# A change to a kernel

A Trainium2 kernel in Tile. Each change is traced through the code before it is run; then its result is given, and at the end why.

## The inputs

From the reference program:

~~~python
D_MODEL = 1024
BATCH = 1
SEQ = 512
DEPTH = 1
HEAD_DIM = 64
NSA_HEADS = 8
NSA_KV_GROUPS = 2
NSA_HPG = NSA_HEADS // NSA_KV_GROUPS
NSA_WIDTH = NSA_HEADS * HEAD_DIM
NSA_KV_WIDTH = NSA_KV_GROUPS * HEAD_DIM
CMP_LEN = 32
CMP_STRIDE = 16
CMP_HIDDEN = 2 * HEAD_DIM
SLC_BLOCK = 64
SLC_TOPN = 16
WINDOW = 512
MOBA_HEADS = 8
MOBA_WIDTH = MOBA_HEADS * HEAD_DIM
MOBA_BLOCK = 256
MOBA_TOPK = 3
TOTAL_HEADS = NSA_HEADS + MOBA_HEADS
Q_CHUNK = 32
RMS_EPS = 1e-6
COL_WIDTHS = (NSA_WIDTH, 6 * NSA_KV_WIDTH, 3 * NSA_HEADS, NSA_WIDTH, 3 * MOBA_WIDTH, MOBA_WIDTH, 2 * D_MODEL)
IN_COLS = NSA_WIDTH + 6 * NSA_KV_WIDTH + 3 * NSA_HEADS + NSA_WIDTH + 3 * MOBA_WIDTH + MOBA_WIDTH + 2 * D_MODEL
kernel_name = 'hybrid_nsa_moba_gated_block'
_drawn_inputs = setup_inputs
def setup_inputs(seed: int = 0) -> dict:
    key = jax.random.key(seed)
    ks = jax.random.split(key, 13)
    def nrm(k, shape, s):
        return jax.random.normal(k, shape, jnp.float32) * s
    return {
        'x': nrm(ks[0], (BATCH, SEQ, D_MODEL), 1.0),
        'norm_pre': 1.0 + nrm(ks[1], (DEPTH, D_MODEL), 0.1),
        'w_in': nrm(ks[2], (DEPTH, D_MODEL, IN_COLS), D_MODEL ** -0.5),
        'cmp_pe_k': nrm(ks[3], (DEPTH, CMP_LEN, HEAD_DIM), 0.1),
        'cmp_w1_k': nrm(ks[4], (DEPTH, CMP_LEN, HEAD_DIM, CMP_HIDDEN), (CMP_LEN * HEAD_DIM) ** -0.5),
        'cmp_w2_k': nrm(ks[5], (DEPTH, CMP_HIDDEN, HEAD_DIM), CMP_HIDDEN ** -0.5),
        'cmp_pe_v': nrm(ks[6], (DEPTH, CMP_LEN, HEAD_DIM), 0.1),
        'cmp_w1_v': nrm(ks[7], (DEPTH, CMP_LEN, HEAD_DIM, CMP_HIDDEN), (CMP_LEN * HEAD_DIM) ** -0.5),
        'cmp_w2_v': nrm(ks[8], (DEPTH, CMP_HIDDEN, HEAD_DIM), CMP_HIDDEN ** -0.5),
        'w_branch_a': nrm(ks[9], (DEPTH, NSA_WIDTH, D_MODEL), NSA_WIDTH ** -0.5),
        'w_branch_b': nrm(ks[10], (DEPTH, MOBA_WIDTH, D_MODEL), MOBA_WIDTH ** -0.5),
        'w_o': nrm(ks[11], (DEPTH, D_MODEL, D_MODEL), D_MODEL ** -0.5),
        'norm_post': 1.0 + nrm(ks[12], (DEPTH, D_MODEL), 0.1),
    }
def setup_inputs(seed=0):
    import zlib
    import numpy as np
    out = dict(_drawn_inputs(seed))
    spreads = {}
    factors = {'cmp_pe_k': 8.0}
    for name, (base, spread) in spreads.items():
        noise = np.random.default_rng([zlib.crc32(name.encode()), seed]).standard_normal(out[name].shape)
        drawn = base * np.exp(spread * noise) if base else spread * noise
        out[name] = __import__('jax').numpy.asarray(drawn.astype(out[name].dtype))
    for name, factor in factors.items():
        out[name] = (out[name] * factor).astype(out[name].dtype)
    return out
~~~

## The kernel

This version passes the check below. Parts that the changes do not touch are left out, as marked.

~~~python
from contextlib import ExitStack
import numpy as np
import concourse.bass as bass
import concourse.tile as tile
from concourse import mybir
from concourse.masks import make_identity
from concourse._compat import with_exitstack
F32 = mybir.dt.float32
F32R = mybir.dt.float32r
AF = mybir.ActivationFunctionType
ALU = mybir.AluOpType
PSUM = bass.MemoryType.PSUM
T = 512
D = 1024
HD = 64
KT = D // 128
NT = T // 128
G, P = 2, 4
NB = 31
BIG = 1.0e30
EPS = 1e-6
C_QA, C_KC, C_KS, C_VS, C_KW, C_VW = 0, 512, 768, 896, 1024, 1152
C_ZA, C_QB, C_KB, C_VB, C_ZB, C_MG = 1304, 1816, 2328, 2840, 3352, 3864
SLOPES = [float(s) for s in (2.0 ** (-8.0 * np.arange(1, 17) / 16)).astype(np.float32)]
SL_A, SL_B = SLOPES[0::2], SLOPES[1::2]
PO = [0, 128, 384, 768]
TO = {0: 0, 2: 512, 3: 768, 1: 1024}
TQ0 = {0: 0, 1: 1, 2: 2, 3: 2}
@with_exitstack
def hybrid_block(ctx, tc, x, norm_pre, w_in, pe_k, w1_k, w2_k, pe_v, w1_v, w2_v,
# ... lines 31 to 33 left out
    norm_pre, norm_post = norm_pre[0], norm_post[0]
# ... lines 35 to 37 left out
    w2 = {"k": w2_k[0], "v": w2_v[0]}
    act, dve, pool, pe_eng = nc.scalar, nc.vector, nc.gpsimd, nc.tensor
    def enter(**kw):
        return ctx.enter_context(tc.tile_pool(**kw))
    const = enter(name="const", bufs=1)
    wraw = enter(name="wraw", bufs=2)
    wspl = enter(name="wspl", bufs=3)
    psum = enter(name="psum", bufs=2, space=PSUM)
    s4 = enter(name="s4", bufs=14)
    zp = enter(name="zp", bufs=4)
    small = enter(name="small", bufs=2)
    def ps(tag, name):
        return psum.tile([128, 512], F32, tag=tag, name=name)
    def s4tile(name):
        return s4.tile([128, 1024], F32R, tag="s4", name=name)
    mm = pe_eng.matmul
    def f(ap):
        return ap.bitcast(F32)
    def bc_row(v):
        return bass.AP(tensor=v.tensor, offset=v.offset, ap=[[0, 128], [1, D]])
    uh = const.tile([128, KT, T], F32R, name="uh")
    ul = const.tile([128, KT, T], F32R, name="ul")
    ident = const.tile([128, 128], F32, name="ident")
    make_identity(nc, ident)
    neghalf = const.tile([128, 1], F32, name="neghalf")
    pool.memset(neghalf, -0.5)
    def cols(c0, n):
        return w_in[:, c0:c0 + n].rearrange("(k p) c -> p k c", p=128)
    class Chunk:
        def __init__(self, name, load, pieces, gen):
            self.name, self.load, self.pieces, self.gen = name, load, pieces, gen
            self.raw, self.slots = None, {}
        def do_load(self):
            if self.raw is None:
                self.raw = wraw.tile([128, 2048], F32, tag="raw", name="raw_" + self.name)
                self.load(self.raw)
        def split_pieces(self, s):
            def get():
                if s not in self.slots:
                    self.slots[s] = wspl.tile([128, 4096 // 2], F32R, tag="ws", name=f"ws_{self.name}_{s}")
                return self.slots[s]
            res = []
            for fn in self.pieces(s):
                def go(fn=fn):
                    src, hi, lo = fn(self.raw, get())
                    act.activation(hi, src, AF.Copy)
                    dve.tensor_tensor(lo, src, f(hi), op=ALU.subtract)
                res.append(go)
            return res
    def std_pieces(s):
        def piece(k0):
            def fn(raw, slot):
                r = raw.rearrange("p (k c) -> p k c", k=8)[:, k0:k0 + 2, s * 128:(s + 1) * 128]
                v = slot.rearrange("p (h k c) -> p h k c", h=2, k=8)
                return r, v[:, 0, k0:k0 + 2], v[:, 1, k0:k0 + 2]
            return fn
        return [piece(k) for k in range(0, 8, 2)]
    def half_pieces(n):
        kk = 1024 // n
        def pieces(s):
            def piece(k):
                def fn(raw, slot):
                    r = raw.rearrange("p (k c) -> p k c", c=n)[:, s * kk + k]
                    v = slot.rearrange("p (h k c) -> p h k c", h=2, c=n)
                    return r, v[:, 0, k], v[:, 1, k]
                return fn
            return [piece(k) for k in range(kk)]
        return pieces
    def pair_pieces(s):
        def piece(k0):
            def fn(raw, slot):
                r = raw.rearrange("p (k g c) -> p k g c", k=8, g=2)[:, k0:k0 + 2, :, s * 64:(s + 1) * 64]
                v = slot.rearrange("p (h k g c) -> p h k g c", h=2, k=8, g=2)
                return r, v[:, 0, k0:k0 + 2], v[:, 1, k0:k0 + 2]
            return fn
        return [piece(k) for k in range(0, 8, 2)]
    def w1_pieces(s):
        def piece(k0):
            def fn(raw, slot):
                r = raw.rearrange("p (l e) -> p l e", l=16)[:, 8 * s + k0:8 * s + k0 + 2]
                v = slot.rearrange("p (l h e) -> p l h e", l=8, h=2)
                return r, v[:, k0:k0 + 2, 0], v[:, k0:k0 + 2, 1]
            return fn
        return [piece(k) for k in range(0, 8, 2)]
    def proj(slot, dst, kts=range(KT), rh=None, rl=None):
        rh, rl = rh or (lambda k: uh[:, k]), rl or (lambda k: ul[:, k])
        v = slot.rearrange("p (h k c) -> p h k c", h=2, k=8)
        kts = list(kts)
        for n, k in enumerate(kts):
            mm(dst, v[:, 0, k], rh(n), start=(n == 0), stop=False)
            mm(dst, v[:, 0, k], rl(n), start=False, stop=False)
            mm(dst, v[:, 1, k], rh(n), start=False, stop=(n == len(kts) - 1))
            yield 0.65
    def std_gen(name, evac):
        def gen(ch):
            for s in range(2):
                pt = ps("mm", f"mm_{name}_{s}")
                yield from proj(ch.slots[s], pt)
                evac(s, pt)
                yield "slot"
        return gen
    def load_std(c0):
        def load(raw):
            nc.sync.dma_start(raw.rearrange("p (k c) -> p k c", k=8), cols(c0, 256))
        return load
    def load_two(c0, c1):
        def load(raw):
            r = raw.rearrange("p (k g c) -> p k g c", k=8, g=2)
            nc.sync.dma_start(r[:, :, 0], cols(c0, 128))
            nc.sync.dma_start(r[:, :, 1], cols(c1, 128))
        return load
    qs, kst, klo, vst, zs, zpair = {}, {}, {}, {}, {}, {}
    def evac_q(name):
        def evac(pt):
            t = s4tile("q_" + name)
            qs[name] = t
            v = t.rearrange("p (s q) -> p s q", s=2)
            act.activation(v[0:64, 0], pt[0:64], AF.Copy, scale=-0.125)
            act.activation(v[64:128, 1], pt[64:128], AF.Copy, scale=-0.125)
            dve.scalar_tensor_tensor(v[64:128, 0], pt[0:64], -0.125, f(v[0:64, 0]),
                                     op0=ALU.mult, op1=ALU.subtract)
            dve.scalar_tensor_tensor(v[0:64, 1], pt[64:128], -0.125, f(v[64:128, 1]),
                                     op0=ALU.mult, op1=ALU.subtract)
        return evac
    def evac_k(name):
        def evac(pt):
            t = s4tile("k_" + name)
            l = small.tile([128, T], F32R, tag="klo", bufs=4, name="klo_" + name)
            kst[name], klo[name] = t, l
            v = t.rearrange("p (s q) -> p s q", s=2)
            act.activation(v[0:64, 0], pt[0:64], AF.Copy)
            act.activation(v[64:128, 1], pt[64:128], AF.Copy)
            dve.tensor_tensor(l[0:64], pt[0:64], f(v[0:64, 0]), op=ALU.subtract)
            dve.tensor_tensor(l[64:128], pt[64:128], f(v[64:128, 1]), op=ALU.subtract)
            dve.tensor_copy(v[64:128, 0], v[0:64, 0])
            dve.tensor_copy(v[0:64, 1], v[64:128, 1])
        return evac
    def evac_z(idx):
        def evac(pt):
            sg = small.tile([128, T], F32, tag="ev", name=f"sg_{idx}")
            act.activation(sg, pt, AF.Tanh, scale=0.5)
            if idx % 2 == 0:
                zpair[0] = zp.tile([128, 1024], F32, tag="z", name=f"z_{idx}")
            z = zpair[0][:, (idx % 2) * 512:(idx % 2) * 512 + 512]
            zs[idx] = z
            dve.scalar_tensor_tensor(z, sg, 1.0, pt, op0=ALU.add, op1=ALU.mult)
        return evac
    def run(g):
        for _ in g:
            pass
    k2T = {}
    def evac_c(kv):
        def evac(pt):
            t = early.tile([128, 2, 256], F32, name="k2T_" + kv)
            k2T[kv] = t
            v = pt.rearrange("p (t r) -> p t r", r=2)
            act.activation(t[0:64, 0], v[0:64, :, 0], AF.Copy)
            dve.tensor_copy(t[64:128, 0], v[0:64, :, 1])
            act.activation(t[0:64, 1], v[64:128, :, 0], AF.Copy)
            dve.tensor_copy(t[64:128, 1], v[64:128, :, 1])
        return evac
    def w1_gen(kv):
        def gen(ch):
            bh, bl = blk[kv]
            pt = ps("mm", "mm_w1_" + kv)
            for s in range(2):
                v = ch.slots[s].rearrange("p (l e) -> p l e", l=8)
                for l in range(8):
                    lp = 8 * s + l
                    mm(pt[:62, 0:256], bh[:, lp], v[:, l], start=(lp == 0), stop=False)
                    mm(pt[:62, 0:256], bl[:, lp], v[:, l], start=False, stop=(lp == 15))
                    yield 0.22
                yield "slot"
            compress_tail(kv, pt)
        return gen
    def load_w1(kv):
        def load(raw):
            nc.sync.dma_start(raw.rearrange("p (l e) -> p l e", l=16),
                              w1[kv].rearrange("(l r) d e -> (r d) l e", r=2))
        return load
    def vb_gen(c):
        def gen(ch):
            banks = [ps("mm", f"mm_vb{c}_{b}") for b in range(2)]
            for s in range(2):
# ... lines 222 to 249 left out
    def load_pair(c0, c):
        def load(raw):
            r = raw.rearrange("p (k g c) -> p k g c", k=8, g=2)
            for g in range(G):
                nc.sync.dma_start(r[:, :, g], cols(c0 + g * 256 + c * 128, 128))
        return load
    def two_evacs(a, b):
        return lambda s, pt: (a, b)[s](pt)
    mst, mparts, ysp, gtile = {}, {}, {}, {}
    def load_ab(c):
        def load(raw):
            r = raw.rearrange("p (k c) -> p k c", k=8)
            wa = w_a[:, c * 256:c * 256 + 256].rearrange("(g k d) c -> g d k c", g=2, k=4)
            for g in range(2):
                nc.sync.dma_start(r[g * 64:(g + 1) * 64, 0:4], wa[g])
            nc.sync.dma_start(r[:, 4:8], w_b[:, c * 256:c * 256 + 256].rearrange("(k p) c -> p k c", p=128))
        return load
    def gate_evac(which, c):
        def evac(s, pt):
            if s == 0:
                gtile[which] = s4.tile([128, 1024], F32, tag="s4", name=f"g{which}_{c}")
            g = gtile[which][:, s * 512:(s + 1) * 512]
            act.activation(g, pt, AF.Tanh, scale=0.5)
            mparts[which, 2 * c + s] = g
        return evac
    def ab_gen(c):
        def gen(ch):
            for s in range(2):
# ... lines 278 to 288 left out
                if m < 4:
                    t = zp.tile([128, 1024], F32R, tag="z", name=f"m_{m}")
                else:
                    t = (s4 if m < 6 else mp).tile([128, 1024], F32R, tag="s4" if m < 6 else f"m{m}", name=f"m_{m}")
                t = t.rearrange("p (h q) -> p h q", h=2)
                mst[m] = t
                act.activation(t[:, 0], ga, AF.Copy)
                dve.tensor_tensor(t[:, 1], ga, f(t[:, 0]), op=ALU.subtract)
                yield "slot"
        return gen
    def load_wo(n, h):
        def load(raw):
            nc.sync.dma_start(raw.rearrange("p (k c) -> p k c", k=4),
                              w_o[h * 512:(h + 1) * 512, n * 512:(n + 1) * 512]
                              .rearrange("(k p) c -> p k c", p=128))
        return load
    def sel(ch, a, b):
        return Chunk(ch, a, std_pieces, b)
    early_chunks = [
        sel("kcvc", load_std(C_KC), std_gen("kcvc", two_evacs(evac_c("k"), evac_c("v")))),
        sel("ksw", load_two(C_KS, C_KW), std_gen("ksw", two_evacs(evac_k("ks"), evac_k("kw")))),
    ]
    for kv in "kv":
        early_chunks.append(Chunk("w1" + kv, load_w1(kv), w1_pieces, w1_gen(kv)))
    for c in range(2):
        early_chunks.append(Chunk(f"qa{c}", load_pair(C_QA, c), pair_pieces,
                                  std_gen(f"qa{c}", two_evacs(evac_q(f"a{2 * c}"), evac_q(f"a{2 * c + 1}")))))
    za = [Chunk(f"za{c}", load_pair(C_ZA, c), pair_pieces,
# ... lines 317 to 326 left out
    merge_chunks = [ga[0], gb[0], ga[1], gb[1], ab[0], ga[2], gb[2], ab[1], ga[3], gb[3], ab[2], ab[3]]
    wo0_banks = []
    wo1 = {}
    def wo0_gen(h):
        def gen(ch):
            for s in range(2):
                v = ch.slots[s].rearrange("p (h k c) -> p h k c", h=2, k=2)
                for k in range(2):
                    kk = 4 * h + 2 * s + k
                    for tt in range(NT):
                        if kk == 0:
                            wo0_banks.append(ps("st"[tt // 2], f"wo0_{tt}"))
                        a = slice(tt * 128, tt * 128 + 128)
                        o = wo0_banks[tt]
                        mm(o, mst[kk][:, 0, a], v[:, 0, k], start=(kk == 0), stop=False)
                        mm(o, mst[kk][:, 0, a], v[:, 1, k], start=False, stop=False)
                        mm(o, mst[kk][:, 1, a], v[:, 0, k], start=False, stop=(kk == KT - 1))
                        yield 0.65
                yield "slot"
        return gen
    def wo1_gen(h):
        def gen(ch):
            wo1[h] = (ch.slots[0], ch.slots[1])
            yield 0.0
        return gen
    end_chunks = [Chunk(f"wo0{h}", load_wo(0, h), half_pieces(512), wo0_gen(h)) for h in range(2)]
    stream = early_chunks + fill_chunks + merge_chunks + end_chunks
    pos = {c.name: i for i, c in enumerate(stream)}
    state = {"done": -1}
    def stream_gen():
        for i, ch in enumerate(stream):
            for j in (i, i + 1, i + 2):
                if j < len(stream) and (j <= i + 1 or True):
                    if j == i + 2:
                        continue
                    stream[j].do_load()
            if i == 0:
                for s in range(2):
                    for go in ch.split_pieces(s):
                        go()
            nxt = stream[i + 1] if i + 1 < len(stream) else None
            todo = nxt.split_pieces(0) if nxt else []
            s = 0
            for y in ch.gen(ch):
                if y == "slot":
                    for go in todo:
                        go()
                    todo = []
                    if s == 0 and nxt:
                        todo = nxt.split_pieces(1)
                    s += 1
                else:
                    yield y
                    if todo:
                        todo.pop(0)()
            if i + 2 < len(stream):
                stream[i + 2].do_load()
            state["done"] = i
            yield 0.0
    sg = stream_gen()
    def fill(us):
        while us > 0 and (state["done"] < pos["gb1"] or state.get("open")):
            try:
                us -= next(sg)
            except StopIteration:
                return
    def drain_to(name):
        while state["done"] < pos[name]:
            try:
                next(sg)
            except StopIteration:
                return
    early_cm = tc.tile_pool(name="early", bufs=1)
    early = early_cm.__enter__()
    def rstd_of(ss, r, eps):
        dve.tensor_scalar(r, ss, 1.0 / D, eps, op0=ALU.mult, op1=ALU.add)
        pool.tensor_tensor(r, r, neghalf, op=ALU.pow)
    xt = []
    for tt in range(NT):
        t = early.tile([128, D], F32, name=f"x_{tt}")
        (nc.sync if tt % 2 == 0 else nc.scalar).dma_start(t, x[tt * 128:(tt + 1) * 128])
        xt.append(t)
        if tt == 0:
            npre = early.tile([128, D], F32, name="npre")
            nc.scalar.dma_start(npre, bc_row(norm_pre))
        if tt == 1:
            ra = early.tile([128, KT, 280], F32, name="ra")
            nc.sync.dma_start(ra[:, :, 0:128], cols(C_VS, 128))
            nc.sync.dma_start(ra[:, :, 128:280], cols(C_VW, 152))
    wa_hl = early.tile([128, 2, KT, 280], F32R, name="wa_hl")
    gates = const.tile([128, NT, 24], F32, name="gates")
    for tt in range(NT):
        a = slice(tt * 128, tt * 128 + 128)
        sq = s4.tile([128, D], F32, tag="s4", name=f"sq_{tt}")
        ss = early.tile([128, 1], F32, name=f"ss_{tt}")
        r = early.tile([128, 1], F32, name=f"rs_{tt}")
        act.activation(sq, xt[tt], AF.Square, accum_out=ss)
        rstd_of(ss, r, EPS)
        dve.scalar_tensor_tensor(xt[tt], xt[tt], r, npre, op0=ALU.mult, op1=ALU.mult)
        for hlf in range(2):
            pt = ps("t", f"ut_{tt}_{hlf}")
            for k in range(4):
                kk = 4 * hlf + k
                pe_eng.transpose(pt[:, k * 128:(k + 1) * 128], xt[tt][:, kk * 128:(kk + 1) * 128], ident)
            pv = pt.rearrange("p (k t) -> p k t", k=4)
            hi = uh[:, 4 * hlf:4 * hlf + 4, a]
            act.activation(hi, pv, AF.Copy)
            dve.tensor_tensor(ul[:, 4 * hlf:4 * hlf + 4, a], pv, f(hi), op=ALU.subtract)
        if tt == 0:
            for k in range(0, KT, 2):
                act.activation(wa_hl[:, 0, k:k + 2], ra[:, k:k + 2], AF.Copy)
                dve.tensor_tensor(wa_hl[:, 1, k:k + 2], ra[:, k:k + 2], f(wa_hl[:, 0, k:k + 2]), op=ALU.subtract)
    vst["slc"], vst["win"] = s4tile("v_slc"), s4tile("v_win")
    for tt in range(NT):
        a = slice(tt * 128, tt * 128 + 128)
        pt = ps("s", f"pa_{tt}")
        for k in range(KT):
            mm(pt[:, 0:280], uh[:, k, a], wa_hl[:, 0, k], start=(k == 0), stop=False)
            mm(pt[:, 0:280], uh[:, k, a], wa_hl[:, 1, k], start=False, stop=False)
            mm(pt[:, 0:280], ul[:, k, a], wa_hl[:, 0, k], start=False, stop=(k == KT - 1))
        for n, key in enumerate(("slc", "win")):
            src = pt[:, n * 128:(n + 1) * 128].rearrange("p (h d) -> p h d", h=2)
            dst = vst[key].rearrange("p (t h w d) -> p t h w d", t=4, h=2, w=2)
            act.activation(dst[:, tt, :, 0], src, AF.Copy)
            dve.tensor_tensor(dst[:, tt, :, 1], src, f(dst[:, tt, :, 0]), op=ALU.subtract)
        act.activation(gates[:, tt], pt[:, 256:280], AF.Tanh, scale=0.5)
        pool.tensor_scalar(gates[:, tt], gates[:, tt], 0.5, 0.5, op0=ALU.mult, op1=ALU.add)
    early_cm.__exit__(None, None, None)
    early_cm = tc.tile_pool(name="early2", bufs=1)
    early = early_cm.__enter__()
    kcs = const.tile([128, 2, 32], F32R, name="kcs")
    kcl = const.tile([128, 2, 32], F32R, name="kcl")
    pool.memset(f(kcs), 0.0)
    pool.memset(f(kcl), 0.0)
    vcs = const.tile([128, 2, 128], F32R, name="vcs")
    blk, pe2, w2t = {}, {}, {}
    for kv in "kv":
        p16 = early.tile([16, 128], F32, name="p16_" + kv)
        nc.gpsimd.dma_start(p16, pe[kv].rearrange("(l r) d -> l (r d)", r=2))
        w2t[kv] = early.tile([128, 2, 64], F32, name="w2_" + kv)
        for i in range(2 if kv == "k" else 1):
            nc.gpsimd.dma_start(w2t[kv][:, i], w2[kv])
        pt = ps("t", "ps_pe_" + kv)
        pe_eng.transpose(pt[:, 0:16], p16, ident[0:16, 0:16])
        pe2[kv] = early.tile([128, 16], F32, name="pe2_" + kv)
        dve.tensor_copy(pe2[kv], pt[:, 0:16])
    def build_blocks(kv):
        b = early.tile([128, 16, 62], F32, tag="blk", bufs=2, name="blk_" + kv)
        bh = early.tile([128, 16, 62], F32R, name="blkh_" + kv)
        bl = early.tile([128, 16, 62], F32R, name="blkl_" + kv)
        src = k2T[kv].rearrange("p g (n l) -> p l g n", l=8)
        for h in range(2):
            o = b[:, 8 * h:8 * h + 8].rearrange("p l (g n) -> p l g n", g=2)
            dve.tensor_tensor(o, src[:, :, :, h:h + NB],
                              pe2[kv][:, 8 * h:8 * h + 8, None, None].to_broadcast([128, 8, 2, NB]), op=ALU.add)
        act.activation(bh, b, AF.Copy)
        dve.tensor_tensor(bl, b, f(bh), op=ALU.subtract)
        blk[kv] = (bh, bl)
    def compress_tail(kv, pt):
        h0 = early.tile([62, 128], F32, name="h0_" + kv)
        h1 = early.tile([62, 128], F32, name="h1_" + kv)
        act.activation(h0, pt[:62, 0:128], AF.Copy)
        dve.tensor_tensor(h0, pt[:62, 128:256], h0, op=ALU.add)
        act.activation(h1, h0, AF.Tanh, scale=0.5)
        dve.scalar_tensor_tensor(h0, h1, 1.0, h0, op0=ALU.add, op1=ALU.mult)
        ph = ps("t", "ph_" + kv)
        pe_eng.transpose(ph[:, 0:62], h0, ident[0:62, 0:62])
        if kv == "k":
            hT = early.tile([128, 62], F32, name="hT")
            dve.tensor_scalar(hT, ph[:, 0:62], 0.5, None, op0=ALU.mult)
            pk = ps("t", "pk")
            mm(pk[:, 0:62], w2t["k"].rearrange("p a b -> p (a b)"), hT, start=True, stop=True)
            src = pk[:, 0:62].rearrange("p (g n) -> p g n", g=2)
            act.activation(kcs[:, :, 0:NB], src, AF.Copy)
            dve.tensor_tensor(kcl[:, :, 0:NB], src, f(kcs[:, :, 0:NB]), op=ALU.subtract)
        else:
            hr = early.tile([128, 2, 4, 32], F32, name="hr")
            pool.memset(hr, 0.0)
            src = ph[:, 0:62].rearrange("p (g n) -> p g n", g=2)
            for r4 in range(4):
                dve.tensor_scalar(hr[:, :, r4, 0:NB], src, 0.5, None, op0=ALU.mult)
            pv = ps("t", "pv")
            for g in range(G):
                mm(pv[:, g * 64:(g + 1) * 64], hr[:, g].rearrange("p a b -> p (a b)"), w2t["v"][:, 0],
                   start=True, stop=True)
            src = pv[:, 0:128].rearrange("p (g d) -> p g d", g=2)
            act.activation(vcs[:, :, 0:64], src, AF.Copy)
            dve.tensor_tensor(vcs[:, :, 64:128], src, f(vcs[:, :, 0:64]), op=ALU.subtract)
    drain_to("kcvc")
    build_blocks("k")
# ... lines 517 to 519 left out
    att_cm = tc.tile_pool(name="att", bufs=1)
    att = att_cm.__enter__()
    dbase = att.tile([128, T], F32, name="dbase")
    pool.iota(dbase, pattern=[[-1, T]], base=384, channel_multiplier=1, allow_small_or_imprecise_dtypes=True)
    pool.affine_select(out=dbase, in_=dbase, pattern=[[-1, T]], compare_op=ALU.is_ge, fill=BIG,
                       base=384, channel_multiplier=1)
    distc = att.tile([128, NT, 32], F32, name="distc")
    pool.iota(distc, pattern=[[128, NT], [-16, 32]], base=-31, channel_multiplier=1,
              allow_small_or_imprecise_dtypes=True)
    pool.affine_select(out=distc, in_=distc, pattern=[[128, NT], [-16, 32]], compare_op=ALU.is_ge, fill=BIG,
                       base=-31, channel_multiplier=1)
    pool.memset(distc[:, :, NB:32], BIG)
    pth = [att.tile([128, 1408], F32R, name=f"pth{i}") for i in range(2)]
    ptl = [att.tile([128, 1408], F32R, name=f"ptl{i}") for i in range(2)]
    for t in pth + ptl:
        pool.memset(f(t[:, TO[3]:TO[3] + 128]), 0.0)
    pch, pcl, csc = {}, {}, {}
    def cmp_scores(g):
        sp = ps("s", f"sc_{g}")
        r = slice(64 * g, 64 * g + 64)
        for i in range(NT):
            for p in range(P):
                q = qs[f"a{p}"][:, g * 512 + i * 128:g * 512 + i * 128 + 128]
                o = sp[:, i * 128 + p * 32:i * 128 + p * 32 + 32]
                mm(o, q, kcs[:, g], start=True, stop=False)
                mm(o, q[r], kcl[r, g], start=False, stop=True)
        both = s4.tile([128, 1024], F32, tag="s4", name=f"sc_{g}")
        bias, sc = both[:, 0:512], both[:, 512:1024]
        b = bias.rearrange("p (i h n) -> p i h n", i=4, h=4)
        for p in range(P):
            pool.tensor_scalar(b[:, :, p], distc, SL_A[4 * g + p], None, op0=ALU.mult)
        s3 = sc.rearrange("p (a n) -> p a n", n=32)
        dve.tensor_tensor(sc, sp, bias, op=ALU.add)
        st = small.tile([128, 2, 16], F32, tag="cst", name=f"cst_{g}")
        dve.tensor_reduce(st[:, 0], s3, axis=mybir.AxisListType.X, op=ALU.min)
        dve.tensor_scalar(st[:, 0], st[:, 0], 1e20, None, op0=ALU.min)
        dve.tensor_tensor(s3, s3, st[:, 0, :, None].to_broadcast([128, 16, 32]), op=ALU.subtract)
        act.activation(sc, sc, AF.Exp, scale=-1.0)
        dve.tensor_reduce(st[:, 1], s3, axis=mybir.AxisListType.X, op=ALU.add)
        dve.tensor_scalar(st[:, 1], st[:, 1], 1e-30, None, op0=ALU.max)
        dve.reciprocal(st[:, 1], st[:, 1])
        dve.tensor_tensor(st[:, 1].rearrange("p (i h) -> p i h", i=4), st[:, 1].rearrange("p (i h) -> p i h", i=4),
                          gates[:, :, 4 * g:4 * g + 4], op=ALU.mult)
        dve.tensor_tensor(s3, s3, st[:, 1, :, None].to_broadcast([128, 16, 32]), op=ALU.mult)
        csc[g] = sc
    def cmp_transpose(g):
        sc = csc[g]
        tp = ps("t", f"tc_{g}")
        for i in range(NT):
            pe_eng.transpose(tp[:, i * 128:(i + 1) * 128], sc[:, i * 128:(i + 1) * 128], ident)
        h = att.tile([128, T], F32R, name=f"pch_{g}")
        l = att.tile([128, T], F32R, name=f"pcl_{g}")
        act.activation(h, tp, AF.Copy)
        dve.tensor_tensor(l, tp, f(h), op=ALU.subtract)
        pch[g], pcl[g] = h, l
    biases = {}
    def bias_of(key, slope):
        if key not in biases:
            t = att.tile([128, T], F32, tag="bias", bufs=2, name=f"bias_{key}")
            pool.tensor_scalar(t, dbase, slope, None, op0=ALU.mult)
            biases.clear()
            biases[key] = t
        return biases[key]
    pstate = {}
    def qk_part(u, i):
        un = units[u]
        if i == NT - 1:
            pt_ = att.tile([128, 1280], F32, tag="p", bufs=2, name=f"p_{u}")
            st = small.tile([128, 2, 4], F32, tag="st", bufs=3, name=f"st_{u}")
# ... lines 589 to 592 left out
        h = un["half"]
        r = slice(64 * h, 64 * h + 64)
        sp = ps("s", f"s_{u}_{i}")
        q = qs[un["q"]][:, h * 512 + i * 128:h * 512 + i * 128 + 128]
        mm(sp[:, 0:nn], q, kst[un["k"]][:, h * 512:h * 512 + nn], start=True, stop=False)
        mm(sp[:, 0:nn], q[r], klo[un["k"]][r, 0:nn], start=False, stop=True)
        pp = pt_[:, PO[i]:PO[i] + n]
        dve.tensor_tensor_reduce(pp, sp[:, 0:n], bias[:, 384 - 128 * i:512], 1.0, 3.0e38, ALU.add, ALU.min,
                                 st[:, 0, i:i + 1])
        act.activation(pp, pp, AF.Exp, bias=st[:, 0, i:i + 1], scale=-1.0, accum_out=st[:, 1, i:i + 1])
    def norm_part(u):
        un = units[u]
        pt_, st, _ = pstate[u]
        r = st[:, 1]
        dve.tensor_scalar(r, r, 1e-30, None, op0=ALU.max)
        dve.reciprocal(r, r)
        if un["gate"] is not None:
            dve.tensor_tensor(r, r, gates[:, :, un["gate"]], op=ALU.mult)
        for i in range(NT - 1, -1, -1):
            pp = pt_[:, PO[i]:PO[i] + 128 * (i + 1)]
            (dve if i >= 2 else pool).tensor_scalar(pp, pp, st[:, 1, i:i + 1], None, op0=ALU.mult)
    def t_part(u, bank):
        pt_ = pstate[u][0]
        h, l = pth[u % 2], ptl[u % 2]
        tp = ps("t", f"t_{u}_{bank}")
        if bank == 0:
            blocks, c0 = [(0, i) for i in range(4)], TO[0]
# ... lines 620 to 629 left out
    def pv_part(u):
        un = units[u]
        first, last = un["first"], un["last"]
# ... lines 633 to 644 left out
        for j in range(NT):
            q0 = TQ0[j]
            n = 512 - 128 * q0
            mm(o[:, q0 * 128:512], v[:, j, vh], h[:, TO[j]:TO[j] + n], start=(first and j == 0), stop=False)
            mm(o[:, q0 * 128:512], v[:, j, vh], l[:, TO[j]:TO[j] + n], start=False, stop=(last and j == 3))
        if last:
            zt, half = un["z"]
            mine, other = slice(64 * half, 64 * half + 64), slice(64 - 64 * half, 128 - 64 * half)
            t = small.tile([128, T], F32, tag="ev", name=f"ot_{u}")
            act.activation(t[mine], o[other], AF.Copy, scale=0.5)
            dve.scalar_tensor_tensor(t[mine], o[mine], 0.5, t[mine], op0=ALU.mult, op1=ALU.add)
            pool.tensor_tensor(zs[zt][mine], t[mine], zs[zt][mine], op=ALU.mult)
            if half == 1 and zt >= 4:
                split_y(zt - 4)
                split_y(zt)
    def split_y(zt):
        br, n = ("a", zt) if zt < 4 else ("b", zt - 4)
        y = s4tile(f"ys_{br}{n}")
        ysp[br, n] = y
        act.activation(y[:, 0:512], zs[zt], AF.Copy)
        dve.tensor_tensor(y[:, 512:1024], zs[zt], f(y[:, 0:512]), op=ALU.subtract)
    units = []
    for p in range(P):
        for g in range(G):
            for b, kk in ((1, "s"), (2, "w")):
                units.append(dict(q=f"a{p}", half=g, k="k" + kk, v=({"s": "slc", "w": "win"}[kk], g),
                                  slope=SL_A[4 * g + p], bias=f"a{g}{p}", gate=8 * b + 4 * g + p,
                                  cmp=(g, p), first=b == 1, last=b == 2, z=(p, g)))
    NA = len(units)
    for hb in range(8):
        t, h = divmod(hb, 2)
        units.append(dict(q=f"b{t}", half=h, k=f"b{t}", v=(f"b{t}", h), slope=SL_B[hb], bias=f"b{hb}",
                          gate=None, cmp=None, first=True, last=True, z=(4 + t, h)))
    NU = len(units)
    cmp_scores(0)
    def need(u):
        if u >= NA and (u - NA) % 2 == 0:
            drain_to(f"qkb{(u - NA) // 2}")
    per = [5.5 for s in range(NU + 2)]
    for s in range(NU + 2):
        f3 = per[s] / 3
        if s < NU:
            need(s)
            qk_part(s, 3)
            qk_part(s, 2)
        fill(f3)
        if s < NU:
            qk_part(s, 1)
# ... lines 693 to 696 left out
        if s in (1, 2):
            cmp_transpose(s - 1)
        fill(f3)
        if 0 <= s - 2:
            pv_part(s - 2)
        if 0 <= s - 1 < NU:
            t_part(s - 1, 0)
            t_part(s - 1, 1)
        fill(f3)
        if 0 <= s - 1 < NU:
            t_part(s - 1, 2)
    att_cm.__exit__(None, None, None)
    mp = enter(name="mp", bufs=1)
    npost = mp.tile([128, D], F32, name="npost")
    nc.scalar.dma_start(npost, bc_row(norm_post))
    wo1h = mp.tile([128, 2, KT, 512], F32R, name="wo1h")
    run(sg)
    for h in range(2):
        raw = wraw.tile([128, 2048], F32, tag="raw", name=f"raw_wo1{h}")
        load_wo(1, h)(raw)
        r = raw.rearrange("p (k c) -> p k c", k=4)
        for k in range(4):
            act.activation(wo1h[:, 0, 4 * h + k], r[:, k], AF.Copy)
            dve.tensor_tensor(wo1h[:, 1, 4 * h + k], r[:, k], f(wo1h[:, 0, 4 * h + k]), op=ALU.subtract)
    for tt in range(NT):
        a = slice(tt * 128, tt * 128 + 128)
        xr = wraw.tile([128, 2048], F32, tag="raw", name=f"xr_{tt}")[:, 0:D]
        nc.sync.dma_start(xr, x[a])
        o0 = wo0_banks[tt]
        ss = small.tile([128, 4], F32, tag="ss", name=f"sso_{tt}")
        sq = small.tile([128, T], F32, tag="ev", name=f"sqo_{tt}")
        act.activation(sq, o0, AF.Square, accum_out=ss[:, 0:1])
        o1 = ps(("mm", "o")[tt % 2], f"wo1_{tt}")
        for k in range(KT):
            mm(o1, mst[k][:, 0, a], wo1h[:, 0, k], start=(k == 0), stop=False)
            mm(o1, mst[k][:, 0, a], wo1h[:, 1, k], start=False, stop=False)
            mm(o1, mst[k][:, 1, a], wo1h[:, 0, k], start=False, stop=(k == KT - 1))
        sq = small.tile([128, T], F32, tag="ev", name=f"sqp_{tt}")
        act.activation(sq, o1, AF.Square, accum_out=ss[:, 1:2])
        dve.tensor_tensor(ss[:, 2:3], ss[:, 0:1], ss[:, 1:2], op=ALU.add)
        rstd_of(ss[:, 2:3], ss[:, 3:4], 4.0 * EPS)
        for n, o in enumerate((o0, o1)):
            c = slice(n * 512, n * 512 + 512)
            res = small.tile([128, T], F32, tag="ev", name=f"res_{tt}_{n}")
            dve.scalar_tensor_tensor(res, o, ss[:, 3:4], npost[:, c], op0=ALU.mult, op1=ALU.mult)
            dve.tensor_tensor(xr[:, c], res, xr[:, c], op=ALU.add)
            nc.sync.dma_start(out[a, c], xr[:, c])
_INS = ['x', 'norm_pre', 'w_in', 'cmp_pe_k', 'cmp_w1_k', 'cmp_w2_k', 'cmp_pe_v', 'cmp_w1_v', 'cmp_w2_v',
        'w_branch_a', 'w_branch_b', 'w_o', 'norm_post']
_OUTS = [((1, 512, 1024), 'float32')]
def kernel(**inputs):
    import numpy as _np
    import concourse.bacc as _bacc
    import concourse.tile as _tile
    from concourse import mybir as _mybir
    from concourse.bass_utils import run_bass_kernel_spmd as _run
    nc = _bacc.Bacc("TRN2", target_bir_lowering=False, num_devices=1)
    arrays, args = {}, []
    for name in _INS:
        a = _np.ascontiguousarray(inputs[name])
        arrays[f"in_{name}_dram"] = a
        args.append(nc.dram_tensor(f"in_{name}_dram", a.shape, _mybir.dt.from_np(a.dtype), kind="ExternalInput").ap())
    for i, (shape, dtype) in enumerate(_OUTS):
        dt = _mybir.dt.from_np(_np.dtype(dtype))
        args.append(nc.dram_tensor(f"out_{i}_dram", shape, dt, kind="ExternalOutput").ap())
# ... lines 762 to 767 left out
~~~

## The check

Each version is built for the chip and then run in the instruction-level simulator with its race detector on. The run must end, and the outputs must be finite and agree with the reference within bounds. A version can fail by a data race, a semaphore race, a deadlock, NaN or inf, wrong values, a read of memory that it has not written, or a refusal by the build. The simulator fills memory that was never written with NaN and refuses most reads of bytes that still belong to an earlier tile. Tile gives a tile its slot at its first write; tiles of one tag take their slots in the order in which the code first writes them, while other ready work may be reordered; a deadlock over slots is found when the kernel is built.

## Change 1, to the kernel above

~~~diff
--- before.py
+++ after.py
@@ -360,10 +360,6 @@
                     if j == i + 2:
                         continue
                     stream[j].do_load()
-            if i == 0:
-                for s in range(2):
-                    for go in ch.split_pieces(s):
-                        go()
             nxt = stream[i + 1] if i + 1 < len(stream) else None
             todo = nxt.split_pieces(0) if nxt else []
             s = 0
@@ -401,56 +397,159 @@
     def rstd_of(ss, r, eps):
         dve.tensor_scalar(r, ss, 1.0 / D, eps, op0=ALU.mult, op1=ALU.add)
         pool.tensor_tensor(r, r, neghalf, op=ALU.pow)
-    xt = []
-    for tt in range(NT):
-        t = early.tile([128, D], F32, name=f"x_{tt}")
-        (nc.sync if tt % 2 == 0 else nc.scalar).dma_start(t, x[tt * 128:(tt + 1) * 128])
-        xt.append(t)
-        if tt == 0:
-            npre = early.tile([128, D], F32, name="npre")
-            nc.scalar.dma_start(npre, bc_row(norm_pre))
-        if tt == 1:
-            ra = early.tile([128, KT, 280], F32, name="ra")
-            nc.sync.dma_start(ra[:, :, 0:128], cols(C_VS, 128))
-            nc.sync.dma_start(ra[:, :, 128:280], cols(C_VW, 152))
+    warm = const.tile([128, 1], F32, name="warm")
+    act.activation(warm, neghalf, AF.Exp)
+    xt = [early.tile([128, D], F32, name=f"x_{tt}") for tt in range(NT)]
+    npre = early.tile([128, D], F32, name="npre")
+    ra = early.tile([128, KT, 280], F32, name="ra")
     wa_hl = early.tile([128, 2, KT, 280], F32R, name="wa_hl")
     gates = const.tile([128, NT, 24], F32, name="gates")
-    for tt in range(NT):
+    def load_x(tt, parts=1):
+        w = D // parts
+        for c in range(0, D, w):
+            nc.sync.dma_start(xt[tt][:, c:c + w], x[tt * 128:(tt + 1) * 128, c:c + w])
+    def load_ra(h):
+        k = slice(4 * h, 4 * h + 4)
+        nc.sync.dma_start(ra[:, k, 0:128], cols(C_VS, 128)[:, k])
+        nc.sync.dma_start(ra[:, k, 128:280], cols(C_VW, 152)[:, k])
+    load_x(0, 2)
+    nc.sync.dma_start(npre, bc_row(norm_pre))
+    load_x(1)
+    load_ra(0)
+    load_ra(1)
+    load_x(2)
+    load_x(3)
+    stream[0].do_load()
+    cvt = {}
+    for kv in "kv":
+        t = s4.tile([128, 1024], F32, tag="s4", name="cv_" + kv)
+        cvt[kv] = t
+        nc.sync.dma_start(t[0:16, 0:128], pe[kv].rearrange("(l r) d -> l (r d)", r=2))
+        for i in range(2 if kv == "k" else 1):
+            nc.sync.dma_start(t[:, 128 + 64 * i:192 + 64 * i], w2[kv])
+    rs, up, sss = {}, {}, {}
+    def x_stats(tt, parts=1):
+        sq = s4.tile([128, D], F32, tag="s4", name=f"sq_{tt}")
+        ss = early.tile([128, 2], F32, name=f"ss_{tt}")
+        rs[tt] = early.tile([128, 1], F32, name=f"rs_{tt}")
+        w = D // parts
+        for n in range(parts):
+            act.activation(sq[:, n * w:n * w + w], xt[tt][:, n * w:n * w + w], AF.Square, accum_out=ss[:, n:n + 1])
+        sss[tt] = ss
+        if parts == 2:
+            dve.tensor_tensor(ss[:, 0:1], ss[:, 0:1], ss[:, 1:2], op=ALU.add)
+            x_stats_r(tt)
+    def x_stats_act(tt):
+        x_stats(tt)
+    def x_stats_r(tt):
+        rstd_of(sss[tt][:, 0:1], rs[tt], EPS)
+    def x_scale(tt, h):
+        c = slice(512 * h, 512 * h + 512)
+        dve.scalar_tensor_tensor(xt[tt][:, c], xt[tt][:, c], rs[tt], npre[:, c], op0=ALU.mult, op1=ALU.mult)
+    def x_transpose(tt, h):
+        pt = ps("to"[h], f"ut_{tt}_{h}")
+        for k in range(4):
+            kk = 4 * h + k
+            pe_eng.transpose(pt[:, k * 128:(k + 1) * 128], xt[tt][:, kk * 128:(kk + 1) * 128], ident)
+        hi = uh[:, 4 * h:4 * h + 4, tt * 128:tt * 128 + 128]
+        up[tt, h] = (pt.rearrange("p (k t) -> p k t", k=4), hi)
+        act.activation(hi, up[tt, h][0], AF.Copy)
+    def x_low(tt, h):
+        pv, hi = up[tt, h]
+        dve.tensor_tensor(ul[:, 4 * h:4 * h + 4, tt * 128:tt * 128 + 128], pv, f(hi), op=ALU.subtract)
+    def wa_hi(k):
+        act.activation(wa_hl[:, 0, k:k + 2], ra[:, k:k + 2], AF.Copy)
+    def wa_lo(k):
+        dve.tensor_tensor(wa_hl[:, 1, k:k + 2], ra[:, k:k + 2], f(wa_hl[:, 0, k:k + 2]), op=ALU.subtract)
+    vst["slc"], vst["win"] = s4tile("v_slc"), s4tile("v_win")
+    apt = {}
+    def a_mm(tt, parts):
         a = slice(tt * 128, tt * 128 + 128)
-        sq = s4.tile([128, D], F32, tag="s4", name=f"sq_{tt}")
-        ss = early.tile([128, 1], F32, name=f"ss_{tt}")
-        r = early.tile([128, 1], F32, name=f"rs_{tt}")
-        act.activation(sq, xt[tt], AF.Square, accum_out=ss)
-        rstd_of(ss, r, EPS)
-        dve.scalar_tensor_tensor(xt[tt], xt[tt], r, npre, op0=ALU.mult, op1=ALU.mult)
-        for hlf in range(2):
-            pt = ps("t", f"ut_{tt}_{hlf}")
-            for k in range(4):
-                kk = 4 * hlf + k
-                pe_eng.transpose(pt[:, k * 128:(k + 1) * 128], xt[tt][:, kk * 128:(kk + 1) * 128], ident)
-            pv = pt.rearrange("p (k t) -> p k t", k=4)
-            hi = uh[:, 4 * hlf:4 * hlf + 4, a]
-            act.activation(hi, pv, AF.Copy)
-            dve.tensor_tensor(ul[:, 4 * hlf:4 * hlf + 4, a], pv, f(hi), op=ALU.subtract)
-        if tt == 0:
-            for k in range(0, KT, 2):
-                act.activation(wa_hl[:, 0, k:k + 2], ra[:, k:k + 2], AF.Copy)
-                dve.tensor_tensor(wa_hl[:, 1, k:k + 2], ra[:, k:k + 2], f(wa_hl[:, 0, k:k + 2]), op=ALU.subtract)
-    vst["slc"], vst["win"] = s4tile("v_slc"), s4tile("v_win")
-    for tt in range(NT):
-        a = slice(tt * 128, tt * 128 + 128)
-        pt = ps("s", f"pa_{tt}")
-        for k in range(KT):
-            mm(pt[:, 0:280], uh[:, k, a], wa_hl[:, 0, k], start=(k == 0), stop=False)
-            mm(pt[:, 0:280], uh[:, k, a], wa_hl[:, 1, k], start=False, stop=False)
-            mm(pt[:, 0:280], ul[:, k, a], wa_hl[:, 0, k], start=False, stop=(k == KT - 1))
+        if tt not in apt:
+            apt[tt] = ps("s", f"pa_{tt}")
+        pt = apt[tt]
+        for n in parts:
+            u, h = ((uh, 0), (ul, 0), (uh, 1))[n]
+            for k in range(KT):
+                mm(pt[:, 0:280], u[:, k, a], wa_hl[:, h, k], start=(n == 0 and k == 0), stop=(n == 2 and k == KT - 1))
+    def a_views(tt):
         for n, key in enumerate(("slc", "win")):
-            src = pt[:, n * 128:(n + 1) * 128].rearrange("p (h d) -> p h d", h=2)
             dst = vst[key].rearrange("p (t h w d) -> p t h w d", t=4, h=2, w=2)
-            act.activation(dst[:, tt, :, 0], src, AF.Copy)
-            dve.tensor_tensor(dst[:, tt, :, 1], src, f(dst[:, tt, :, 0]), op=ALU.subtract)
-        act.activation(gates[:, tt], pt[:, 256:280], AF.Tanh, scale=0.5)
+            yield apt[tt][:, n * 128:(n + 1) * 128].rearrange("p (h d) -> p h d", h=2), dst[:, tt, :, 0], dst[:, tt, :, 1]
+    def a_evac_act(tt):
+        for src, hi, lo in a_views(tt):
+            act.activation(hi, src, AF.Copy)
+        act.activation(gates[:, tt], apt[tt][:, 256:280], AF.Tanh, scale=0.5)
         pool.tensor_scalar(gates[:, tt], gates[:, tt], 0.5, 0.5, op0=ALU.mult, op1=ALU.add)
+    def a_evac_dve(tt):
+        for src, hi, lo in a_views(tt):
+            dve.tensor_tensor(lo, src, f(hi), op=ALU.subtract)
+    first = [p for sl in range(2) for p in stream[0].split_pieces(sl)]
+    both = (0, 1)
+    wt = ps("mm", "warmup")
+    def keep_warm(n):
+        for _ in range(n):
+            mm(wt[:, 0:128], ident, ident, start=True, stop=True)
+    with tc.manual_schedule():
+        keep_warm(13)
+        x_stats(0, 2)
+        for h in both:
+            x_scale(0, h)
+        for h in both:
+            x_transpose(0, h)
+        keep_warm(8)
+        wa_hi(0)
+        x_stats_act(1)
+        for h in both:
+            x_low(0, h)
+        wa_lo(0)
+        x_stats_r(1)
+        wa_hi(2)
+        wa_hi(4)
+        wa_hi(6)
+        for h in both:
+            x_scale(1, h)
+        a_mm(0, (0, 1))
+        wa_lo(2)
+        wa_lo(4)
+        wa_lo(6)
+        for h in both:
+            x_transpose(1, h)
+        x_stats_act(2)
+        a_mm(0, (2,))
+        for h in both:
+            x_low(1, h)
+        x_stats_r(2)
+        x_stats_act(3)
+        for h in both:
+            x_scale(2, h)
+        x_stats_r(3)
+        a_mm(1, (0, 1, 2))
+        for h in both:
+            x_transpose(2, h)
+        a_evac_act(0)
+        for h in both:
+            x_low(2, h)
+        for h in both:
+            x_scale(3, h)
+        a_mm(2, (0, 1))
+        for h in both:
+            x_transpose(3, h)
+        for h in both:
+            x_low(3, h)
+        a_mm(2, (2,))
+        a_evac_dve(0)
+        a_evac_act(1)
+        a_evac_dve(1)
+        a_mm(3, (0, 1, 2))
+        for p in first[:4]:
+            p()
+        a_evac_act(2)
+        a_evac_dve(2)
+        for p in first[4:]:
+            p()
+        a_evac_act(3)
+        a_evac_dve(3)
     early_cm.__exit__(None, None, None)
     early_cm = tc.tile_pool(name="early2", bufs=1)
     early = early_cm.__enter__()
@@ -461,14 +560,11 @@
     vcs = const.tile([128, 2, 128], F32R, name="vcs")
     blk, pe2, w2t = {}, {}, {}
     for kv in "kv":
-        p16 = early.tile([16, 128], F32, name="p16_" + kv)
-        nc.gpsimd.dma_start(p16, pe[kv].rearrange("(l r) d -> l (r d)", r=2))
-        w2t[kv] = early.tile([128, 2, 64], F32, name="w2_" + kv)
-        for i in range(2 if kv == "k" else 1):
-            nc.gpsimd.dma_start(w2t[kv][:, i], w2[kv])
+        t = cvt[kv]
+        w2t[kv] = t[:, 128:256].rearrange("p (a b) -> p a b", a=2)
         pt = ps("t", "ps_pe_" + kv)
-        pe_eng.transpose(pt[:, 0:16], p16, ident[0:16, 0:16])
-        pe2[kv] = early.tile([128, 16], F32, name="pe2_" + kv)
+        pe_eng.transpose(pt[:, 0:16], t[0:16, 0:128], ident[0:16, 0:16])
+        pe2[kv] = t[:, 256:272]
         dve.tensor_copy(pe2[kv], pt[:, 0:16])
     def build_blocks(kv):
         b = early.tile([128, 16, 62], F32, tag="blk", bufs=2, name="blk_" + kv)
~~~

### Trace

1. The diff, hunk by hunk.
- `stream_gen`: the `if i == 0` split of chunk 0 is removed. It touches tag `ws` (bufs=3) and `raw`.
- Prologue: adds `warm`. `xt`, `npre`, `ra`, `wa_hl` and `gates` are created ahead, with loads now all on `nc.sync`. New s4 tiles `cv_k` and `cv_v` are added.
- Prologue compute becomes functions: `x_stats`, `x_scale`, `x_transpose` (tags `t` and `o`), `x_low`, `wa_hi`/`wa_lo`, `a_mm` (tag `s`), `a_evac_act`/`a_evac_dve`. `keep_warm` writes one `mm` tile. All are called inside `tc.manual_schedule()`.
- Compression weights: `p16`, `w2t` and `pe2` become slices of `cvt[kv]`.

2. Does chunk 0 still get split before `kcvc` is multiplied? `stream[0].do_load()` runs before `first = [p for sl in range(2) for p in stream[0].split_pieces(sl)]`. Each slot yields four pieces, so `first[:4]` covers slot 0 and `first[4:]` slot 1. `get()` stores the tiles in `ch.slots`, which `proj(ch.slots[s], pt)` reads. In `stream_gen`, `do_load` skips because `raw` is not None. The removed work is fully re-issued. Two `ws` tiles are in use out of three slots; the next one belongs to chunk 1 slot 0, as before.

3. Who writes the `cvt` bytes before they are read? `t[0:16, 0:128]` is filled by DMA from `pe`. `t[:, 128:192]` is filled from `w2` (and 192:256 for "k"). `t[:, 256:272]` is filled by `dve.tensor_copy`. The transpose reads `t[0:16, 0:128]`. `compress_tail` reads both halves only for "k"; for "v" it reads `w2t["v"][:, 0]`, columns 128:192. All these bytes are written first.

4. Is the s4 ring short? bufs=14. In the prologue the tiles are cv_k, cv_v, sq_0..sq_3, v_slc and v_win: 8. The sq tiles have no reader after the Square. The cv tiles end at the compression. After the prologue come the two k tiles and four q tiles, which fit within 14 even with both cv tiles held. No cycle shows here.

5. Statistics. `ss` is [128, 2]. For `parts == 2` both columns are written by `accum_out` and then added into column 0. For `parts == 1` only column 0 is written, and `x_stats_r` reads `[:, 0:1]`. No unwritten byte is read. `rstd_of` uses SBUF operands on gpsimd, which is allowed.

6. Accumulation order in `a_mm`: n=0 is uh×hi with start at k=0, n=1 is ul×hi, and n=2 is uh×lo with stop at k=7. The sum has the same three products as before. For tt=0, all four `wa_hi` calls and both `x_low(0, h)` calls come before `a_mm(0, (0, 1))`, and all `wa_lo` calls come before `a_mm(0, (2,))`. Each `pa` tile has a whole bank to itself, so other groups opened in between do not clear its bits: the Trainium skill's PSUM page limits a first matmul's clearing to its own 2 KiB bank.

7. Warm-up: `wt` is written by matmuls of `ident` by `ident`, 128 fp32 columns inside one bank. Nobody reads it. The operands are written by `make_identity`, and 21 overwrites each start their own group. One `mm` slot is occupied until the last of them. `warm` is likewise written only, from the memset `neghalf`.

8. Slots of tags `t` and `o`. `"to"[h]` gives each half its own tag with two slots. ut_0 and ut_1 take slots 0 and 1. ut_2 needs ut_0's release, that is the activation in `x_transpose(0, h)` and `x_low(0, h)`; both are written before `x_transpose(2, h)`. ut_3 needs ut_1's release, and `x_low(1, h)` is also earlier. Consistent.

9. Slots of tag `s`. `ps` passes no bufs, so `psum` with bufs=2 gives two slots. pa_0 is first written in `a_mm(0, (0, 1))` and takes slot 0. pa_1 in `a_mm(1, (0, 1, 2))` takes slot 1. pa_2 is first written in `a_mm(2, (0, 1))` and needs a slot from pa_0. Which accesses of pa_0 must end first? They are its matmuls, `a_evac_act(0)` and `a_evac_dve(0)`, whose `dve.tensor_tensor(lo, src, f(hi), ...)` reads `src` from `apt[0]`.

10. Where does `a_evac_dve(0)` stand? The written order is: `a_evac_act(0)`, `x_low(2, h)`, `x_scale(3, h)`, `a_mm(2, (0, 1))`, `x_transpose(3, h)`, `x_low(3, h)`, `a_mm(2, (2,))`, `a_evac_dve(0)`. So pa_0's last reader comes after the first write to its successor. Could VectorE run it ahead anyway? On VectorE, `x_low(3, h)` precedes `a_evac_dve(0)`. `x_low(3, h)` reads ut_3, written by `x_transpose(3, h)`, and that stands on TensorE behind `a_mm(2, (0, 1))`.

11. Closing the chain in written order: `a_mm(2, (0, 1))` waits for `a_evac_dve(0)`. That sits in the VectorE queue behind `x_low(3, h)`. That waits for `x_transpose(3, h)`, which sits in the TensorE queue behind `a_mm(2, (0, 1))`. The Trainium skill's TensorE page states that matmuls start and complete in program order, with only weight loads pulled ahead, and VectorE is strict FIFO. A transpose is a matmul, so neither queue escapes. The cycle is independent of timing.

12. Could pa_1's slot serve instead? `a_evac_act(1)` and `a_evac_dve(1)` stand later still, so neither slot is free. Could the scheduler lift `x_transpose(3, h)` over the blocked matmul? Outside the block ready work may be reordered, and that would open the cycle. The block is `tc.manual_schedule()`, whose name and use fix the written order; its body is not printed, which is the one uncertainty.

13. The rest of the block, briefly. pa_3 in `a_mm(3, (0, 1, 2))` needs pa_1, and `a_evac_act(1)` and `a_evac_dve(1)` both precede it. `a_evac_dve(2)` and `a_evac_dve(3)` follow their own matmuls. Only pa_2 is out of order. The omitted lines of `pv_part`, `ab_gen`, `vb_gen` and the others come after this block and do not decide it.

14. Weighing. Values, written bytes and operand legality hold in steps 2 to 8. The fault is the two-slot ring `s`: pa_2's first write is placed before pa_0's last read, with a TensorE–VectorE dependency closing the loop. With the written order kept, it is met while the slots are assigned at build, before any value is computed. The forecast is a deadlock over the `s` slots; the residual chance rests on the manual block still permitting reordering.

Verdict before the run: it deadlocks (chance of passing: 10 in 100).

### Result

The version deadlocked.

~~~text
DeadlockException: Deadlock detected!
Tile raw_w1k_480 (needed by I-481, InstDMACopy from kernel.py::215) is waiting for a slot of tag 'raw' of pool 'wraw' (bufs=2); all of that tag's slots are held by raw_kcvc_108, raw_ksw_399.
Tile pa_2_281 (needed by I-282, InstMatmult from kernel.py::474) is waiting for a slot of tag 's' of pool 'psum' (bufs=2); all of that tag's slots are held by pa_0_180, pa_1_236.
If the tiles on a line above must be live at the same time, raise bufs= for their tag or give some of them another tag.
  line 858, in kernel: with _tile.TileContext(nc) as tc:
~~~

## Trying a fix

Steps 10 and 11 found this fault: `pa_2_281` lacks one of the two `s` slots, held by `pa_0_180` and `pa_1_236`. The `raw` line follows: `raw_kcvc_108` awaits the later `first` pieces. The repair puts `a_evac_dve(0)` before `a_mm(2, (0, 1))`.

~~~diff
--- before.py
+++ after.py
@@ -533,4 +533,5 @@
         for h in both:
             x_scale(3, h)
+        a_evac_dve(0)
         a_mm(2, (0, 1))
         for h in both:
@@ -539,5 +540,4 @@
             x_low(3, h)
         a_mm(2, (2,))
-        a_evac_dve(0)
         a_evac_act(1)
         a_evac_dve(1)
~~~

All readers of `pa_0` now precede the first write of `pa_2`, and those of `pa_1` already precede `pa_3`, so two `s` slots suffice. `a_evac_dve(0)` still follows `a_evac_act(0)`, whose high parts it reads. The `first` pieces can then run and free `raw_kcvc`. No tile or byte is added. The remaining risk is a fault later in the stream, among left-out lines, that the build's early stop concealed. Chance of passing: 85 in 100.

The patched version passed the check.

The pass confirms that the moved evacuation breaks the cycle and that no fault stood hidden behind it in the stream, left-out lines included, so far as the check reaches; the patched version was not run on a chip. The patch cures the fault for the check. It gives up only the placing of `a_evac_dve(0)` behind `x_low(3, h)` on VectorE; the rest of the change stays.

## Why change 1 failed

The rule, from the two slots of `ps` and the queues of step 11: where the written order is kept on each engine, a third tile of a two-slot tag needs the last use of one of the two tiles that hold the slots to stand, in its engine's queue, ahead of any work that waits, directly or through another queue, for the third tile's first write. Here neither `pa_0` nor `pa_1` was done with before `pa_2`.

Before the change, each `pa` tile was filled and evacuated in one loop trip, so its last reader stood ahead of every later trip's first write.

On a chip. The build stops while the instructions are being ordered, so no program exists and nothing reaches a chip.

The trace in hindsight. Steps 9 to 11 decided it and hold. Step 12 left open whether `tc.manual_schedule()` permits reordering, since its body is not printed; the deadlock bears out that the written order stands, because the later work was not lifted over the blocked matmul. The `raw` line was not foreseen; it follows from the same stall and went with it. The message could not confirm steps 4 and 8 in full, as `x_transpose(3, h)` and the k and q tiles stand behind the blocked matmul. The pass of the patched version does: no shortage showed in the s4, `t` or `o` tags.

To carry over. When a loop is unrolled into a hand-ordered block, check for each tag that, at the first write of a new tile, fewer than `bufs` earlier tiles of the tag still have a use written later, counting reads and writes on every engine.
